# A change to a kernel

A Trainium2 kernel in Tile. Each change is traced through the code before it is run; then its result is given, and at the end why.

## The inputs

From the reference program:

~~~python
D_MODEL = 2048
BATCH = 1
SEQ = 256
DEPTH = 1
N_MEM = 256
HEAD_DIM = 128
N_ATTN_HEADS = 8
ATTN_WIDTH = N_ATTN_HEADS * HEAD_DIM
CONV_CH = D_MODEL // 2
MIX_WIDTH = ATTN_WIDTH + CONV_CH
IN_WIDTH = 3 * ATTN_WIDTH + 2 * CONV_CH
CONV_K = 31
MOBA_BLOCK = 256
MOBA_TOPK = 3
Q_CHUNK = 64
N_BUCKETS = 32
MAX_DISTANCE = 2048
N_CROSS_HEADS = 4
CROSS_HEAD_DIM = 128
CROSS_WIDTH = N_CROSS_HEADS * CROSS_HEAD_DIM
D_FF = 4 * D_MODEL
EPS = 1e-6
kernel_name = "hybrid_moba_conformer_xattn_block"
_drawn_inputs = setup_inputs
def setup_inputs(seed: int = 0) -> dict:
    key = jax.random.key(seed)
    ks = jax.random.split(key, 24)
    f32 = jnp.float32
    nrm = lambda k, shape, s: jax.random.normal(k, shape, f32) * s
    gain = lambda k, shape: 1.0 + 0.02 * jax.random.normal(k, shape, f32)
    L = DEPTH
    return {
        "x": jax.random.normal(ks[0], (BATCH, SEQ, D_MODEL), f32),
        "mem": jax.random.normal(ks[1], (BATCH, N_MEM, D_MODEL), f32),
        "g_mix": gain(ks[2], (L, D_MODEL)),
        "w_in": nrm(ks[3], (L, D_MODEL, IN_WIDTH), D_MODEL ** -0.5),
        "conv_w": nrm(ks[4], (L, CONV_K, CONV_CH), CONV_K ** -0.5),
        "conv_b": nrm(ks[5], (L, CONV_CH), 0.02),
        "conv_ln_g": gain(ks[6], (L, CONV_CH)),
        "conv_ln_b": nrm(ks[7], (L, CONV_CH), 0.02),
        "w_out": nrm(ks[8], (L, MIX_WIDTH, D_MODEL), MIX_WIDTH ** -0.5),
        "rel_bias": nrm(ks[9], (N_BUCKETS, N_ATTN_HEADS), 0.5),
        "g_cross": gain(ks[10], (L, D_MODEL)),
        "g_mem": gain(ks[11], (L, D_MODEL)),
        "wq_c": nrm(ks[12], (L, D_MODEL, CROSS_WIDTH), D_MODEL ** -0.5),
        "wk_c": nrm(ks[13], (L, D_MODEL, CROSS_WIDTH), D_MODEL ** -0.5),
        "wv_c": nrm(ks[14], (L, D_MODEL, CROSS_WIDTH), D_MODEL ** -0.5),
        "wo_c": nrm(ks[15], (L, CROSS_WIDTH, D_MODEL), CROSS_WIDTH ** -0.5),
        "g_mlp": gain(ks[16], (L, D_MODEL)),
        "w1": nrm(ks[17], (L, D_MODEL, D_FF), D_MODEL ** -0.5),
        "w2": nrm(ks[18], (L, D_FF, D_MODEL), D_FF ** -0.5),
        "g_final": gain(ks[19], (D_MODEL,)),
    }
def setup_inputs(seed=0):
    import zlib
    import numpy as np
    out = dict(_drawn_inputs(seed))
    spreads = {}
    factors = {'g_mix': 5.311,
     'conv_b': 3.026,
     'conv_ln_g': 5.439,
     'conv_ln_b': 6.724,
     'g_cross': 8.0,
     'g_mem': 8.0,
     'g_mlp': 10.147,
     'g_final': 8.443}
    for name, (base, spread) in spreads.items():
        noise = np.random.default_rng([zlib.crc32(name.encode()), seed]).standard_normal(out[name].shape)
        drawn = base * np.exp(spread * noise) if base else spread * noise
        out[name] = __import__('jax').numpy.asarray(drawn.astype(out[name].dtype))
    for name, factor in factors.items():
        out[name] = (out[name] * factor).astype(out[name].dtype)
    return out
~~~

## The kernel

This version passes the check below.

~~~python
import math
from contextlib import ExitStack
import concourse.bass as bass
import concourse.tile as tile
from concourse import mybir
from concourse.masks import make_identity
from concourse._compat import with_exitstack
F32 = mybir.dt.float32
F32R = mybir.dt.float32r
AF = mybir.ActivationFunctionType
OP = mybir.AluOpType
AX = mybir.AxisListType
P = 128
T = 256
D = 2048
KT = D // P
CONV_CH = 1024
CONV_K = 31
N_HEADS = 8
N_CROSS = 4
N_BUCKETS = 32
MAX_DISTANCE = 2048
EPS = 1e-6
SCALE = 128 ** -0.5
MASK = -1.0e30
U0, V0, QK0, MK0, MV0, WOUT0, WQ0, WO0, MLP0, NSTEP = 0, 16, 24, 40, 44, 48, 64, 68, 72, 200
G_MIX, G_CROSS, G_MEM, G_MLP, CB, LG, LB, CW = 0, 16, 32, 48, 64, 72, 80, 88
NPAR = CW + 8 * CONV_K
RAW_BUFS = 4
SPLIT_BUFS = 3
AHEAD = 2
WOUT_ORDER = [(0, 0), (1, 0), (2, 0), (0, 1), (1, 1), (2, 1), (3, 0), (3, 1)]
STEP_US = 5.25
PARTED = {2: (3, 7, 11), 6: (24, 28, 32), 24: (3, 7, 11), 50: (3, 7, 11), 77: (24, 28, 32),
          104: (3, 7, 11), 136: (3, 7, 11), 168: (3, 7, 11)}
WARM = 14
ROOM = 128
ACT_SHIFT = (0, 0, 96, 96)
S_SHIFT = {"a0": 32, "a1": 32, "c0": 96, "c1": 96}
MIX_STEP = 16
def bucket(d):
    half = N_BUCKETS // 2
    if d < half:
        return d
    b = half + int(math.log(d / half) / math.log(MAX_DISTANCE / half) * (N_BUCKETS - half))
    return min(b, N_BUCKETS - 1)
class Metered:
    def __init__(self, eng):
        self.eng, self.at = eng, 0.0
    def __getattr__(self, name):
        op = getattr(self.eng, name)
        def issue(out, *args, **kw):
            self.at += 0.12 + 1.05e-3 * out.free_size()
            return op(out, *args, **kw)
        return issue
class Bank:
    def __init__(self, ap):
        self.ap = ap
        self.begun = False
@with_exitstack
def tile_hybrid_block(ctx: ExitStack, tc: tile.TileContext, xT, memT, w, par, rel, gfin, out):
    nc = tc.nc
    act, dve, pool, pe = nc.scalar, Metered(nc.vector), nc.gpsimd, nc.tensor
    ctx.enter_context(tc.manual_schedule())
    sb = ctx.enter_context(tc.tile_pool(name="sb", bufs=1))
    ps = ctx.enter_context(tc.tile_pool(name="ps", bufs=1, space=bass.MemoryType.PSUM))
    dr = ctx.enter_context(tc.tile_pool(name="dr", bufs=1, space=bass.MemoryType.DRAM))
    count = [0]
    def nm(s):
        count[0] += 1
        return f"{s}_{count[0]}"
    def ring(shape=(P, 512)):
        return sb.tile(list(shape), F32, tag="ring", name=nm("ring"), bufs=7)
    def small():
        return sb.tile([P, 16], F32, tag="small", name=nm("small"), bufs=4)
    def bank(tag):
        return Bank(ps.tile([P, 512], F32, tag=tag, name=nm(tag), bufs={"mm": 4, "cv": 2, "sm": 2}[tag]))
    def mm(bk, o, lhsT, rhs, stop):
        pe.matmul(o, lhsT=lhsT, rhs=rhs, start=not bk.begun, stop=stop, skip_group_check=True)
        bk.begun = True
    def mm3(bk, o, a, b, stop):
        mm(bk, o, a[0], b[0], False)
        mm(bk, o, a[0], b[1], False)
        mm(bk, o, a[1], b[0], stop)
    ident = sb.tile([P, P], F32, name="ident")
    ones = sb.tile([P, P], F32, name="ones")
    part = sb.tile([P, NPAR], F32, name="part")
    rr = sb.tile([P, 16], F32, name="rr")
    def col(base, i):
        return part[:, base + i:base + i + 1]
    hT = [sb.tile([P, 4, T], F32, tag=f"hT{g}", name=f"hT{g}") for g in range(4)]
    raw, wh, wl = {}, {}, {}
    def load(j):
        if j < NSTEP:
            raw[j] = sb.tile([P, 2048], F32, tag="raw", name=f"raw{j}", bufs=RAW_BUFS)
            if j:
                nc.sync.dma_start(raw[j], w[j])
    nc.sync.dma_start(part[:, 0:CB], par[:, 0:CB])
    load(0)
    for i in range(4):
        act.dma_start(hT[0][:, i, :], xT[:, i, :])
        nc.sync.dma_start(raw[0][:, i * 512:(i + 1) * 512], w[0, :, i * 512:(i + 1) * 512])
    for g in range(1, 4):
        nc.sync.dma_start(hT[g], xT[:, 4 * g:4 * g + 4, :])
        load(g)
    nc.sync.dma_start(part[:, CB:], par[:, CB:])
    relt = sb.tile([8, N_BUCKETS], F32, name="relt")
    nc.sync.dma_start(relt, rel)
    pool.memset(ones, 1.0)
    make_identity(nc, ident)
    act.activation(rr[:, 14:15], ones[:, 0:1], AF.Copy)
    warm = bank("sm")
    for i in range(WARM):
        pe.transpose(warm.ap[:, (i % 4) * P:(i % 4 + 1) * P], ones, ident)
    hooks = {}
    def at(place, j, fn, frac=0):
        hooks.setdefault((place, j), []).append((frac, fn))
    def run_hooks(place, j):
        for _, fn in hooks.pop((place, j), []):
            fn()
    def split_tiles(j):
        first = MIX_STEP if V0 <= j < QK0 or MV0 <= j < WOUT0 else 0
        for x, d in (("wh", wh), ("wl", wl)):
            d[j] = sb.tile([P, 2048 + ROOM], F32R, tag=x, name=f"{x}{j}", bufs=SPLIT_BUFS)[:, first:first + 2048]
    def split_high(j):
        if j < NSTEP:
            split_tiles(j)
            act.activation(wh[j], raw[j], AF.Copy)
    def on_pool(j):
        return 8 <= j < WOUT0 and j % 7 == 4
    def split_low(j):
        if j < NSTEP:
            if on_pool(j):
                for i in range(4):
                    s = slice(i * 512, (i + 1) * 512)
                    pool.tensor_sub(wl[j][:, s], raw[j][:, s], wh[j].bitcast(F32)[:, s])
            else:
                dve.tensor_sub(wl[j], raw[j], wh[j].bitcast(F32))
    act_tiles = {}
    def shifted(tag, shift, name=None):
        t = sb.tile([P, 8 * T + ROOM], F32R, tag=tag, name=nm(name or tag))
        return tuple(t[:, shift + i * 4 * T:shift + (i + 1) * 4 * T].rearrange("p (a b) -> p a b", a=4)
                     for i in range(2))
    def new_act(g):
        act_tiles[g] = shifted(f"act{g}", (ACT_SHIFT[g] + MIX_STEP) % ROOM)
    def split_act(g, src, gain, i):
        hi, lo = act_tiles[g]
        c = col(gain, 4 * g + i)
        act.activation(hi[:, i, :], src[:, i, :], AF.Copy, scale=c)
        dve.scalar_tensor_tensor(lo[:, i, :], src[:, i, :], c, hi.bitcast(F32)[:, i, :],
                                 op0=OP.mult, op1=OP.subtract)
    def split_act_group(g, src, gain):
        new_act(g)
        for i in range(4):
            split_act(g, src, gain, i)
    def act_pair(kt):
        hi, lo = act_tiles[kt // 4]
        return hi[:, kt % 4, :], lo[:, kt % 4, :]
    class Stats:
        def __init__(self, n, eps):
            self.n, self.eps, self.acc = n, eps, None
        def add(self, src, eng):
            if self.acc is None:
                self.acc = sb.tile([P, 2, T], F32, tag="acc512", name=nm("acc512"))
                act.activation(self.acc, src, AF.Square)
            else:
                sq = ring((P, 2, T))
                act.activation(sq, src, AF.Square)
                eng.tensor_tensor(self.acc, self.acc, sq, op=OP.add)
        def group(self, src, eng):
            self.add(src[:, 0:2, :], eng)
            self.add(src[:, 2:4, :], eng)
        def fold(self):
            dve.tensor_tensor(self.acc[:, 0, :], self.acc[:, 0, :], self.acc[:, 1, :], op=OP.add)
        def totals(self):
            bk = bank("sm")
            for t in range(2):
                mm(bk, bk.ap[:, t:t + 1], self.acc[:, 0, t * P:(t + 1) * P], ones[:, 0:1], True)
            self.tot = bk.ap
        def chain(self, r):
            rsqrt(self.tot[:, 0:2], r, 2, self.n, self.eps)
    def rsqrt(tot, r, k, n, eps):
        s = small()
        v, y, a = s[:, 0:k], s[:, k:2 * k], s[:, 2 * k:3 * k]
        dve.tensor_scalar(v, tot, 1.0 / n, eps, op0=OP.mult, op1=OP.add)
        act.activation(y, v, AF.Sqrt)
        dve.reciprocal(y, y)
        dve.tensor_tensor(a, v, y, op=OP.mult)
        dve.tensor_tensor(a, a, y, op=OP.mult)
        dve.tensor_scalar(a, a, -0.5, 1.5, op0=OP.mult, op1=OP.add)
        dve.tensor_tensor(r, y, a, op=OP.mult)
    def spread(r):
        bk = bank("sm")
        for t in range(2):
            pe.transpose(bk.ap[:, t * P:(t + 1) * P], r[:, t:t + 1].to_broadcast([P, P]), ident)
        rb = sb.tile([P, T], F32, tag="Rb", name=nm("Rb"), bufs=2)
        act.copy(rb, bk.ap[:, :T])
        return rb
    def twice(rb):
        return rb.unsqueeze(1).to_broadcast([P, 2, T])
    def pair(ap):
        return ap.rearrange("p (a b) -> p a b", a=2)
    r_x, r_m, r_ln, r_1, r_2, rs_1 = (rr[:, 2 * i:2 * i + 2] for i in range(6))
    dram_rev = dr.tile([8, P * 383], F32, name="dram_rev")
    bias = sb.tile([P, 8, T], F32, tag="acc0", name="bias")
    def make_bias():
        rev = sb.tile([P, 2, T + CONV_K - 1], F32, tag="hp", name="rev", bufs=4)
        rev = rev.rearrange("p a b -> p (a b)")[0:8, 0:512]
        pool.memset(rev[:, 0:384], MASK)
        d = 0
        while d < T:
            e = d
            while e + 1 < T and bucket(e + 1) == bucket(d):
                e += 1
            b = bucket(d)
            pool.tensor_copy(rev[:, 255 - e:256 - d], relt[:, b:b + 1].to_broadcast([8, e - d + 1]))
            d = e + 1
        return rev
    def spread_bias():
        act.dma_start(dram_rev.rearrange("h (p j) -> h p j", p=P),
                      rev[:, 0:383].unsqueeze(1).to_broadcast([8, P, 383]))
    def load_bias():
        nc.sync.dma_start(bias, bass.AP(tensor=dram_rev.tensor, offset=dram_rev.offset + 127,
                                        ap=[[382, P], [P * 383, 8], [1, T]]))
    pe_units = {}
    def weight_stationary(j, banks, kg, acts, kts=4, cols=512, last=None):
        units = []
        nf = cols // P
        for i in range(kts):
            def unit(i=i):
                for m in range(nf):
                    s = slice(i * cols + m * P, i * cols + (m + 1) * P)
                    bk = banks[m // 2]
                    o = bk.ap[:, (m % 2) * T:(m % 2 + 1) * T]
                    hi, lo = acts(kg * 4 + i)
                    h, l = wh[j][:, s], wl[j][:, s]
                    for n, (a, b) in enumerate(((h, hi), (h, lo), (l, hi))):
                        stop = last and i == kts - 1 and n == 2
                        if 3 * (nf * i + m) + n in PARTED.get(j, ()):
                            mm(bk, o[:, 0:64], a, b[:, 0:64], False)
                            mm(bk, o[:, 64:], a, b[:, 64:], stop)
                        else:
                            mm(bk, o, a, b, stop)
            units.append(unit)
        return units
    def act_stationary(j, banks, kg, acts, last, ts=(0, 1), kts=4):
        units = []
        for i in range(kts):
            def unit(i=i):
                hi, lo = acts(kg * 4 + i)
                for t in ts:
                    s = slice(t * P, (t + 1) * P)
                    c = slice(i * 512, (i + 1) * 512)
                    mm3(banks[t], banks[t].ap, (hi[:, s], lo[:, s]), (wh[j][:, c], wl[j][:, c]),
                        last and i == kts - 1)
            units.append(unit)
        return units
    def block(j0, n, kind, acts, evac, place="pre", lag=0, tag="mm"):
        banks = []
        def open_banks():
            banks.extend([bank(tag), bank(tag)])
        for k in range(n):
            def make(k=k):
                if k == 0:
                    open_banks()
                return kind(j0 + k, banks, k, acts, last=(k == n - 1))
            pe_units[j0 + k] = make
        at(place, j0 + n + lag, lambda: evac(banks))
    st_x = Stats(D, EPS)
    RB = {}
    def split_both(j, g):
        new_act(g)
        split_tiles(j)
        for i in range(4):
            s = slice(i * 512, (i + 1) * 512)
            split_act(g, hT[g], G_MIX, i)
            act.activation(wh[j][:, s], raw[j][:, s], AF.Copy)
            dve.tensor_sub(wl[j][:, s], raw[j][:, s], wh[j].bitcast(F32)[:, s])
    split_both(0, 0)
    split_both(1, 1)
    for g in range(4):
        at("late", 2 + g // 2, lambda g=g: st_x.group(hT[g], dve))
    at("late", 4, st_x.fold)
    at("mid", 5, st_x.totals, 3)
    at("mid", 5, lambda: st_x.chain(r_x), 3)
    def spread_x():
        RB["x"] = spread(r_x)
        RB["qk"] = sb.tile([P, 2, T], F32, name="RbS")
        act.activation(RB["qk"][:, 0, :], RB["x"], AF.Copy, scale=SCALE)
        act.copy(RB["qk"][:, 1, :], RB["x"])
    at("mid", 6, spread_x, 1)
    background = []
    hp = {}
    csum = [None]
    def conv_ops(i):
        cv = [None]
        def begin():
            cv[0] = [bank("cv").ap[:, 0:T], bank("cv").ap[:, 0:T]]
        def tap(c, j):
            if c == 0 and j == 0:
                begin()
            src = hp[i][:, c, j:j + T]
            wc = col(CW, (2 * i + c) * CONV_K + j)
            if j == 0:
                dve.tensor_scalar(cv[0][c], src, wc, None, op0=OP.mult)
            else:
                dve.scalar_tensor_tensor(cv[0][c], src, wc, cv[0][c], op0=OP.mult, op1=OP.add)
        def evac():
            for c in range(2):
                act.activation(hp[i][:, c, CONV_K - 1:], cv[0][c], AF.Identity, bias=col(CB, 2 * i + c))
            done = hp[i][:, :, CONV_K - 1:]
            if i == 1:
                csum[0] = sb.tile([P, 2, T], F32, tag="acc512", name="csum")
                pool.tensor_add(csum[0], hp[0][:, :, CONV_K - 1:], done)
            elif i > 1:
                pool.tensor_add(csum[0], csum[0], done)
            return True
        for j in range(CONV_K):
            for c in range(2):
                background.append(lambda c=c, j=j: tap(c, j))
        background.append(evac)
    def evac_u(i, banks):
        hp[i] = sb.tile([P, 2, T + CONV_K - 1], F32, tag="hp", name=f"hp{i}", bufs=4)
        pool.memset(hp[i][:, :, 0:CONV_K - 1], 0.0)
        for c in range(2):
            t = ring((P, 2, T))
            dve.tensor_tensor(t, pair(banks[c].ap), twice(RB["x"]), op=OP.mult)
            act.activation(t[:, 1, :], t[:, 1, :], AF.Sigmoid)
            pool.tensor_mul(hp[i][:, c, CONV_K - 1:], t[:, 0, :], t[:, 1, :])
        conv_ops(i)
    for i in range(4):
        block(U0 + 4 * i, 4, weight_stationary, act_pair, lambda b, i=i: evac_u(i, b), lag=3 if i == 0 else 0)
    memraw = []
    st_m = Stats(D, EPS)
    MIX = ["a0", "a1", "c0", "c1"]
    def load_mem():
        for g in range(4):
            if g % 2 == 0:
                both = sb.tile([P, 8 * T + ROOM], F32, tag=f"mix{MIX[2 + g // 2]}", name=f"mem{g}")
            t = both[:, (g % 2) * 4 * T:(g % 2 + 1) * 4 * T].rearrange("p (a b) -> p a b", a=4)
            nc.sync.dma_start(t, memT[:, 4 * g:4 * g + 4, :])
            memraw.append(t)
    rev = make_bias()
    at("early", 8, spread_bias)
    at("early", 20, load_bias)
    at("early", 5, load_mem)
    for g in range(4):
        at("pre", 8 + g, lambda g=g: st_m.group(memraw[g], pool))
    at("late", 13, st_m.fold)
    at("mid", 15, st_m.totals, 2)
    at("mid", 15, lambda: st_m.chain(r_m), 2)
    def spread_m():
        RB["m"] = spread(r_m)
    at("mid", 16, spread_m, 2)
    for g in range(4):
        at("pre", (38, 39, 40, 42)[g], lambda g=g: split_act_group(g, memraw[g], G_MEM))
    vv = [None]
    def evac_v(b, banks):
        if b == 0:
            vv[0] = sb.tile([P, 2, 1024], F32, tag="acc1", name="vv")
        for t in range(2):
            act.activation(vv[0][:, t, b * 512:(b + 1) * 512], banks[t].ap, AF.Copy, scale=r_x[:, t:t + 1])
    for b in range(2):
        block(V0 + 4 * b, 4, act_stationary, act_pair, lambda bk, b=b: evac_v(b, bk))
    mix = {}
    def mix_tiles(key):
        if key not in mix:
            mix[key] = shifted(f"mix{key}", (S_SHIFT[key] + MIX_STEP) % ROOM)
        return mix[key]
    def evac_split(dst, i, src):
        hi, lo = dst
        act.activation(hi[:, i, :], src, AF.Copy)
        dve.tensor_sub(lo[:, i, :], src, hi.bitcast(F32)[:, i, :])
    def self_attention(b):
        st = {}
        s0 = QK0 + 4 * b + 4
        heads = (2 * b, 2 * b + 1)
        def evac_qk(banks):
            for h, bk in zip(heads, banks):
                st["qk", h] = ring((P, 2, T))
                dve.tensor_tensor(st["qk", h], pair(bk.ap), RB["qk"], op=OP.mult)
        def scores():
            for h in heads:
                bk = bank("sm")
                q, k = st["qk", h][:, 0, :], st["qk", h][:, 1, :]
                mm(bk, bk.ap[:, 0:P], q[:, 0:P], k[:, 0:P], True)
                mm(bk, bk.ap[:, P:3 * P], q[:, P:T], k, True)
                st["s", h] = bk.ap
        def softmax_a():
            for h in heads:
                pr, s = ring(), small()
                st["p", h], st["z", h] = pr, s
                for t, (lo, hi), bs in ((0, (0, P), bias[:, h, P:T]), (1, (P, 3 * P), bias[:, h, :])):
                    dve.tensor_tensor_reduce(pr[:, lo:hi], in0=st["s", h][:, lo:hi], in1=bs, scale=1.0,
                                             scalar=MASK, op0=OP.add, op1=OP.max, accum_out=s[:, t:t + 1])
                dve.tensor_scalar(s[:, 2:4], s[:, 0:2], -1.0, None, op0=OP.mult)
        def softmax_b():
            for h in heads:
                pr, s = st["p", h], st["z", h]
                for t, (lo, hi) in ((0, (0, P)), (1, (P, 3 * P))):
                    act.activation(pr[:, lo:hi], pr[:, lo:hi], AF.Exp, bias=s[:, 2 + t:3 + t],
                                   accum_out=s[:, 4 + t:5 + t])
        def softmax_c():
            for h in heads:
                pr, s = st["p", h], st["z", h]
                dve.reciprocal(s[:, 6:8], s[:, 4:6])
                for t, (lo, hi) in ((0, (0, P)), (1, (P, 3 * P))):
                    act.activation(pr[:, lo:hi], pr[:, lo:hi], AF.Copy, scale=s[:, 6 + t:7 + t])
        def transposes():
            for h in heads:
                bk = bank("sm")
                for i in range(3):
                    pe.transpose(bk.ap[:, i * P:(i + 1) * P], st["p", h][:, i * P:(i + 1) * P], ident)
                st["t", h] = ring()
                act.copy(st["t", h][:, 0:3 * P], bk.ap[:, 0:3 * P])
        def values():
            for h in heads:
                bk = bank("sm")
                c = slice(h * P, (h + 1) * P)
                mm(bk, bk.ap[:, 0:T], vv[0][:, 0, c], st["t", h][:, 0:T], False)
                mm(bk, bk.ap[:, P:T], vv[0][:, 1, c], st["t", h][:, T:3 * P], True)
                st["o", h] = bk.ap[:, 0:T]
        def evac_o():
            for h in heads:
                evac_split(mix_tiles(MIX[h // 4]), h % 4, st["o", h])
        block(QK0 + 4 * b, 4, weight_stationary, act_pair, evac_qk, place="early")
        at("post", s0, scores)
        at("pre", s0 + 1, softmax_a)
        at("late", s0 + 1, softmax_b)
        at("late", s0 + 1, softmax_c)
        at("mid", s0 + 4, transposes, 2)
        at("post", s0 + 4, values)
        at("pre", s0 + 5, evac_o)
    for b in range(4):
        self_attention(b)
    kv = [None, None, None]
    def evac_mk(banks):
        kvt = sb.tile([P, 2048], F32, tag="acc1", name="kvt")
        kv[0] = kvt[:, 0:1024].rearrange("p (a b) -> p a b", a=4)
        kv[1] = kvt[:, 1024:2048].rearrange("p (a b) -> p a b", a=2)
        for n in range(2):
            dve.tensor_tensor(kv[0][:, 2 * n:2 * n + 2, :], pair(banks[n].ap), twice(RB["m"]), op=OP.mult)
    def evac_mv(banks):
        for t in range(2):
            act.activation(kv[1][:, t, :], banks[t].ap, AF.Copy, scale=r_m[:, t:t + 1])
    block(MK0, 4, weight_stationary, act_pair, evac_mk)
    block(MV0, 4, act_stationary, act_pair, evac_mv)
    ln = {}
    st_c = Stats(CONV_CH, EPS)
    def body(i):
        return hp[i][:, :, CONV_K - 1:]
    def ln_mean():
        while background:
            background.pop(0)()
        bk = bank("sm")
        for i in range(2):
            mm(bk, bk.ap[:, 0:T], ones, csum[0][:, i, :], i == 1)
        ln["mean"] = bk.ap[:, 0:T]
    def ln_center():
        m = sb.tile([P, T], F32, tag="Rb", name="mean", bufs=2)
        act.activation(m, ln["mean"], AF.Copy, scale=-1.0 / CONV_CH)
        for i in range(4):
            dve.tensor_tensor(body(i), body(i), twice(m), op=OP.add)
        ln["sq"] = [sb.tile([P, 2, T], F32, tag="acc512", name="lnacc")] + [ring((P, 2, T)) for _ in range(3)]
        for i in range(4):
            act.activation(ln["sq"][i], body(i), AF.Square)
    def ln_sum():
        st_c.acc = ln["sq"][0]
        for i in range(1, 4):
            dve.tensor_tensor(st_c.acc, st_c.acc, ln["sq"][i], op=OP.add)
        st_c.fold()
    def ln_scale(i):
        y = body(i)
        dve.tensor_tensor(y, y, twice(RB["ln"]), op=OP.mult)
        sg, z = ring((P, 2, T)), ring((P, 2, T))
        for c in range(2):
            ct = 2 * i + c
            act.activation(sg[:, c, :], y[:, c, :], AF.Sigmoid, scale=col(LG, ct), bias=col(LB, ct))
            act.activation(z[:, c, :], y[:, c, :], AF.Identity, scale=col(LG, ct), bias=col(LB, ct))
        ln[i] = sg, z
    def ln_silu(i):
        sg, z = ln[i]
        dve.tensor_tensor(z, z, sg, op=OP.mult)
        hi, lo = mix_tiles(MIX[2 + i // 2])
        s = slice(2 * (i % 2), 2 * (i % 2) + 2)
        act.activation(hi[:, s, :], z, AF.Copy)
        dve.tensor_sub(lo[:, s, :], z, hi.bitcast(F32)[:, s, :])
    LN0 = 46
    at("mid", LN0, ln_mean, 2)
    at("post", LN0, ln_center)
    at("late", LN0 + 1, ln_sum)
    at("mid", LN0 + 2, st_c.totals, 3)
    at("mid", LN0 + 2, lambda: st_c.chain(r_ln), 3)
    def spread_ln():
        RB["ln"] = spread(r_ln)
    at("mid", LN0 + 3, spread_ln, 2)
    for i in range(4):
        at("pre", LN0 + 4 + i, lambda i=i: ln_scale(i))
        at("late", LN0 + 4 + i, lambda i=i: ln_silu(i))
    st_1 = Stats(D, EPS)
    def mix_pair(half):
        def acts(kt):
            t = mix[MIX[2 * half + kt // 4]]
            return t[0][:, kt % 4, :], t[1][:, kt % 4, :]
        return acts
    def add_residual(g, banks):
        for n in range(2):
            d = hT[g][:, 2 * n:2 * n + 2, :]
            dve.tensor_tensor(d, pair(banks[n].ap), d, op=OP.add)
    wout_banks = {}
    j = WOUT0
    for b, half in WOUT_ORDER:
        for kg in range(2):
            def make(j=j, b=b, half=half, kg=kg):
                if half == 0 and kg == 0:
                    wout_banks[b] = [bank("cv" if b == 2 else "mm"), bank("cv" if b == 2 else "mm")]
                return weight_stationary(j, wout_banks[b], kg, mix_pair(half), last=half == 1 and kg == 1)
            pe_units[j] = make
            j += 1
        if half == 1:
            def evac(b=b):
                add_residual(b, wout_banks[b])
                split_act_group(b, hT[b], G_CROSS)
                st_1.group(hT[b], dve if b == 3 else pool)
                if b == 3:
                    st_1.fold()
            at("early" if b == 3 else "pre", j, evac)
    at("post", WQ0, st_1.totals)
    def chain_1():
        st_1.chain(r_1)
        dve.tensor_scalar(rs_1, r_1, SCALE, None, op0=OP.mult)
    at("early", WQ0 + 1, chain_1)
    cx = {}
    cx_o = []
    def wq_units(h):
        def make():
            bk = cx["bank", h] = bank("cv")
            o = bk.ap[:, 0:T]
            j = WQ0 + h
            def unit(g):
                def go():
                    for i in range(4):
                        kt = 4 * g + i
                        s = slice(kt * P, (kt + 1) * P)
                        mm3(bk, o, (wh[j][:, s], wl[j][:, s]), act_pair(kt), kt == KT - 1)
                return go
            return [unit(g) for g in range(4)]
        return make
    def cx_q(h):
        cx["q", h] = ring()
        dve.tensor_copy(cx["q", h][:, 0:T], cx["bank", h].ap[:, 0:T])
    def cx_s(h):
        bk = bank("sm")
        for t in range(2):
            mm(bk, bk.ap[:, t * T:(t + 1) * T], cx["q", h][:, t * P:(t + 1) * P], kv[0][:, h, :], True)
        s, pr = small(), ring((P, 2, T))
        cx["p", h], cx["z", h] = pr, s
        sc = pair(bk.ap)
        dve.tensor_reduce(s[:, 0:2], sc, axis=AX.X, op=OP.max)
        dve.scalar_tensor_tensor(s[:, 2:4], s[:, 0:2], -1.0, rs_1, op0=OP.mult, op1=OP.mult)
        for t in range(2):
            act.activation(pr[:, t, :], sc[:, t, :], AF.Exp, bias=s[:, 2 + t:3 + t], scale=rs_1[:, t:t + 1],
                           accum_out=s[:, 4 + t:5 + t])
        dve.reciprocal(s[:, 6:8], s[:, 4:6])
        for t in range(2):
            dve.tensor_scalar(pr[:, t, :], pr[:, t, :], s[:, 6 + t:7 + t], None, op0=OP.mult)
    def cx_t(h):
        bk = bank("sm")
        for m in range(2):
            for t in range(2):
                pe.transpose(bk.ap[:, m * T + t * P:m * T + (t + 1) * P], cx["p", h][:, t, m * P:(m + 1) * P], ident)
        cx["t", h] = ring((P, 2, T))
        act.copy(cx["t", h], pair(bk.ap))
    def cx_v(h):
        bk = bank("sm")
        for m in range(2):
            mm(bk, bk.ap[:, 0:T], kv[1][:, m, h * P:(h + 1) * P], cx["t", h][:, m, :], m == 1)
        cx["o", h] = bk.ap[:, 0:T]
    def cx_e(h):
        if not cx_o:
            mix.clear()
            cx_o.append(mix_tiles("a0"))
        evac_split(cx_o[0], h, cx["o", h])
    for h in range(N_CROSS):
        pe_units[WQ0 + h] = wq_units(h)
        at("early", WQ0 + h + 1, lambda h=h: cx_q(h))
        if h < 3:
            at("mid", WQ0 + h + 1, lambda h=h: cx_s(h), 3 if h == 0 else 2)
        if h < 2:
            at("mid", WQ0 + h + 2, lambda h=h: cx_t(h), 2)
            at("post", WQ0 + h + 2, lambda h=h: cx_v(h))
            at("early", WQ0 + h + 3, lambda h=h: cx_e(h))
    wo_banks = {}
    st_2 = Stats(D, EPS)
    def wo_split0():
        both = [sb.tile([P, 8 * T + ROOM], F32R, tag=f"mix{k}", name=nm("wo0")) for k in ("a1", "c0")]
        mix_hi = [t[:, S_SHIFT[k]:S_SHIFT[k] + 1024] for t, k in zip(both, ("a1", "c0"))]
        mix_lo = [t[:, S_SHIFT[k] + 1024:S_SHIFT[k] + 2048] for t, k in zip(both, ("a1", "c0"))]
        cx["wo0"] = (mix_hi, mix_lo)
        for i in range(2):
            s = slice(i * 1024, (i + 1) * 1024)
            act.activation(mix_hi[i], raw[WO0][:, s], AF.Copy)
        for i in range(2):
            s = slice(i * 1024, (i + 1) * 1024)
            dve.tensor_sub(mix_lo[i], raw[WO0][:, s], mix_hi[i].bitcast(F32))
    def wo_unit(b, k):
        def go():
            if b not in wo_banks:
                wo_banks[b] = [bank("cv" if b == 2 else "mm"), bank("cv" if b == 2 else "mm")]
            banks = wo_banks[b]
            rhs = (cx_o[0][0][:, k, :], cx_o[0][1][:, k, :])
            for m in range(4):
                if b == 0:
                    s = slice((k % 2) * 512 + m * P, (k % 2) * 512 + (m + 1) * P)
                    lhs = (cx["wo0"][0][k // 2][:, s], cx["wo0"][1][k // 2][:, s])
                else:
                    s = slice(k * 512 + m * P, k * 512 + (m + 1) * P)
                    lhs = (wh[WO0 + b][:, s], wl[WO0 + b][:, s])
                bk = banks[m // 2]
                mm3(bk, bk.ap[:, (m % 2) * T:(m % 2 + 1) * T], lhs, rhs, k == 3)
        return go
    U = wo_unit
    wo_plan = {
        68: [lambda: cx_t(2), U(0, 0), lambda: cx_s(3), U(0, 1), lambda: cx_v(2), U(1, 0), lambda: cx_e(2)],
        69: [U(1, 1), lambda: cx_t(3), U(0, 2), lambda: cx_v(3), U(1, 2), lambda: cx_e(3)],
        70: [U(0, 3), U(1, 3), U(2, 0), U(2, 1)],
        71: [U(2, 2), U(2, 3), U(3, 0), U(3, 1), U(3, 2), U(3, 3)],
    }
    for jj, plan in wo_plan.items():
        pe_units[jj] = lambda plan=plan: plan
    def wo_split(b):
        split_act_group(b, hT[b], G_MLP)
    def wo_add(b):
        add_residual(b, wo_banks[b])
    def wo_turn():
        wo_add(0)
        split(71)
        wo_add(1)
        wo_split(0)
        split(72)
    at("post", 70, wo_turn)
    at("early", 72, lambda: wo_split(1))
    at("early", 73, lambda: wo_add(2))
    at("early", 73, lambda: wo_split(2))
    at("early", 74, lambda: wo_add(3))
    at("early", 74, lambda: wo_split(3))
    at("late", 72, lambda: st_2.group(hT[0], pool))
    at("late", 73, lambda: st_2.group(hT[1], pool))
    at("late", 73, lambda: st_2.group(hT[2], pool))
    at("late", 74, lambda: st_2.group(hT[3], dve))
    at("late", 75, st_2.fold)
    at("mid", 76, st_2.totals, 2)
    at("mid", 76, lambda: st_2.chain(r_2), 2)
    def spread_2():
        RB["2"] = spread(r_2)
    at("mid", 77, spread_2, 1)
    sT = {}
    acc = []
    ssq = sb.tile([P, 32], F32, name="ssq")
    gb = []
    def evac_w1(b, banks):
        sT[b] = shifted(f"mix{MIX[b]}", S_SHIFT[MIX[b]], f"s{b}")
        for n in range(2):
            y, s = ring((P, 2, T)), ring((P, 2, T))
            d = slice(2 * n, 2 * n + 2)
            dve.scalar_tensor_tensor(y, pair(banks[n].ap), 0.0, twice(RB["2"]), op0=OP.max, op1=OP.mult)
            act.activation(s, y, AF.Square)
            act.activation(sT[b][0][:, d, :], y, AF.Square)
            dve.tensor_sub(sT[b][1][:, d, :], s, sT[b][0].bitcast(F32)[:, d, :])
    def s_pair(kt):
        hi, lo = sT[kt // 4]
        return hi[:, kt % 4, :], lo[:, kt % 4, :]
    def transpose_h(t, g):
        if not acc:
            acc.extend(sb.tile([P, D], F32, tag=f"acc{i}", name=f"acc{i}") for i in range(2))
        bk = bank("sm")
        for i in range(4):
            pe.transpose(bk.ap[:, i * P:(i + 1) * P], hT[g][:, i, t * P:(t + 1) * P], ident)
        act.copy(acc[t][:, g * 512:(g + 1) * 512], bk.ap)
    for t in range(2):
        for g in range(4):
            at("mid", MLP0 + 17 + 4 * g + t, lambda t=t, g=g: transpose_h(t, g), 2)
    def load_gfin():
        for c in range(4):
            gt = sb.tile([P, 512], F32, tag=f"hT{c}", name=f"gb{c}")
            nc.sync.dma_start(gt, gfin[c * 512:(c + 1) * 512].partition_broadcast(P))
            gb.append(gt)
    at("early", MLP0 + 40, load_gfin)
    def acc_add(t, cb, bk):
        d = acc[t][:, cb * 512:(cb + 1) * 512]
        dve.tensor_tensor(d, bk.ap, d, op=OP.add)
    def acc_square(t, cb):
        d = acc[t][:, cb * 512:(cb + 1) * 512]
        act.activation(ring(), d, AF.Square, accum_out=ssq[:, 8 * t + cb:8 * t + cb + 1])
    def prepare_gain():
        for g in gb:
            pool.tensor_scalar(g, g, -0.5, None, op0=OP.mult)
    at("late", MLP0 + 44, prepare_gain)
    def finish(t, bk):
        st = small()
        part_, v, y, a = (st[:, i:i + 1] for i in range(4))
        r = rr[:, 12 + t:13 + t]
        rows = slice(t * P, (t + 1) * P)
        dve.tensor_reduce(v, ssq[:, 8 * t:8 * t + 3], axis=AX.X, op=OP.add)
        dve.tensor_scalar(part_, v, 1.0 / D, EPS, op0=OP.mult, op1=OP.add)
        ends = [acc[t][:, 1536 + i * T:1536 + (i + 1) * T] for i in range(2)]
        for i, d in enumerate(ends):
            dve.tensor_tensor(d, bk.ap[:, i * T:(i + 1) * T], d, op=OP.add)
        for i, d in enumerate(ends):
            act.activation(ring()[:, 0:T], d, AF.Square, accum_out=ssq[:, 8 * t + 3 + i:8 * t + 4 + i])
            pool.tensor_mul(d, d, gb[3][:, i * T:(i + 1) * T])
        for i in range(2):
            dve.scalar_tensor_tensor(part_ if i == 0 else v, ssq[:, 8 * t + 3 + i:8 * t + 4 + i], 1.0 / D, part_,
                                     op0=OP.mult, op1=OP.add)
        act.activation(y, v, AF.Sqrt)
        dve.reciprocal(y, y)
        dve.scalar_tensor_tensor(a, v, y, y, op0=OP.mult, op1=OP.mult)
        dve.scalar_tensor_tensor(r, a, -3.0, y, op0=OP.add, op1=OP.mult)
        for lo, hi, on_act in ((0, 256, False), (1280, 1664, True), (256, 768, False), (1664, 2048, True),
                               (768, 1280, False)):
            d = acc[t][:, lo:hi]
            if on_act:
                act.activation(d, d, AF.Copy, scale=r)
                act.dma_start(out[rows, lo:hi], d)
            else:
                dve.tensor_scalar(d, d, r, None, op0=OP.mult)
                nc.sync.dma_start(out[rows, lo:hi], d)
    def last_units(jc, banks):
        units = []
        for half in range(2):
            o = banks[1].ap[:, half * T:(half + 1) * T]
            for kg in (2, 3):
                def unit(half=half, kg=kg, o=o):
                    for i in range(4):
                        hi, lo = s_pair(kg * 4 + i)
                        c = slice(i * 512 + half * T, i * 512 + (half + 1) * T)
                        mm3(banks[1], o, (hi[:, P:], lo[:, P:]), (wh[jc + kg][:, c], wl[jc + kg][:, c]),
                            kg == 3 and i == 3)
                units.append(unit)
        return units
    for q in range(4):
        j0 = MLP0 + 32 * q
        for b in range(4):
            block(j0 + 4 * b, 4, weight_stationary, act_pair, lambda bk, b=b: evac_w1(b, bk),
                  lag=2 if q == b == 0 else 0)
        for cb in range(4):
            jc = j0 + 16 + 4 * cb
            if q == 3 and cb == 3:
                banks = []
                def first(kg, jc=jc):
                    def make():
                        if kg == 0:
                            banks.extend([bank("mm"), bank("mm")])
                        return act_stationary(jc + kg, banks, kg, s_pair, False)
                    return make
                pe_units[jc] = first(0)
                pe_units[jc + 1] = first(1)
                pe_units[jc + 2] = lambda jc=jc: (
                    act_stationary(jc + 2, banks, 2, s_pair, False, ts=(0,))
                    + act_stationary(jc + 3, banks, 3, s_pair, True, ts=(0,)))
                pe_units[jc + 3] = lambda jc=jc: last_units(jc, banks)
                at("pre", jc + 3, lambda: finish(0, banks[0]))
                at("post", jc + 3, lambda: finish(1, banks[1]))
                continue
            def evac_w2(banks, q=q, cb=cb):
                for t in range(2):
                    acc_add(t, cb, banks[t])
                    if q == 3:
                        acc_square(t, cb)
                        d = acc[t][:, cb * 512:(cb + 1) * 512]
                        pool.tensor_mul(d, d, gb[cb])
            block(jc, 4, act_stationary, s_pair, evac_w2)
    def fill(until):
        while background and dve.at + 0.4 < until:
            if background.pop(0)():
                break
    def split(j):
        if j == WO0:
            wo_split0()
        elif j < 4:
            split_both(j, j)
        else:
            split_high(j)
            split_low(j)
    DELAYED = {70: 68, 71: 70, 72: 70, 73: 71}
    for j in range(NSTEP):
        start = STEP_US * j
        dve.at = max(dve.at, start)
        run_hooks("early", j)
        if j + AHEAD + 2 < NSTEP and j + AHEAD + 2 not in raw:
            load(j + AHEAD + 2)
        k = j + AHEAD
        if k < 4 or k == WO0:
            split(k)
            run_hooks("pre", j)
        else:
            if k not in DELAYED:
                split_high(k)
            run_hooks("pre", j)
            if on_pool(k):
                fill(start + STEP_US + 0.2)
            else:
                fill(start + 2.4)
                dve.at = max(dve.at, start + 1.9)
            if k not in DELAYED:
                split_low(k)
        run_hooks("late", j)
        fill(start + STEP_US + 0.2)
        units = pe_units[j]()
        mids = sorted(hooks.pop(("mid", j), []), key=lambda x: x[0])
        for i, u in enumerate(units):
            while mids and mids[0][0] <= i:
                mids.pop(0)[1]()
            u()
        for _, fn in mids:
            fn()
        run_hooks("post", j)
        for k, place in DELAYED.items():
            if place == j and k not in wh:
                split(k)
    assert not hooks, list(hooks)
def weight_chunks(np, w_in, wk, wv, w_out, wq, wo, w1, w2):
    chunks = []
    def put(cols, rows):
        a = cols[rows]
        chunks.append(a.reshape(-1, P, a.shape[1]).transpose(1, 0, 2).reshape(P, 2048))
    def rows(g):
        return slice(g * 512, (g + 1) * 512)
    for i in range(4):
        c = np.concatenate([w_in[:, base + ct * P:base + (ct + 1) * P]
                            for ct in (2 * i, 2 * i + 1) for base in (3072, 4096)], axis=1)
        for g in range(4):
            put(c, rows(g))
    for b in range(2):
        for g in range(4):
            put(w_in[:, 2048 + b * 512:2048 + (b + 1) * 512], rows(g))
    for b in range(4):
        c = np.concatenate([w_in[:, base + h * P:base + (h + 1) * P]
                            for h in (2 * b, 2 * b + 1) for base in (0, 1024)], axis=1)
        for g in range(4):
            put(c, rows(g))
    for c in (wk, wv):
        for g in range(4):
            put(c, rows(g))
    for b, half in WOUT_ORDER:
        for g in range(2):
            put(w_out[:, b * 512:(b + 1) * 512], rows(2 * half + g))
    for h in range(N_CROSS):
        put(wq[:, h * P:(h + 1) * P], slice(None))
    for b in range(4):
        put(wo[:, b * 512:(b + 1) * 512], slice(None))
    for q in range(4):
        for b in range(4):
            for g in range(4):
                put(w1[:, q * 2048 + b * 512:q * 2048 + (b + 1) * 512], rows(g))
        for cb in range(4):
            for g in range(4):
                put(w2[:, cb * 512:(cb + 1) * 512], rows(4 * q + g))
    return np.stack(chunks)
def kernel(**inputs):
    import numpy as np
    import concourse.bacc as bacc
    from concourse.bass_utils import run_bass_kernel_spmd
    a = {k: np.asarray(v) for k, v in inputs.items()}
    def features(v):
        return np.ascontiguousarray(v.reshape(T, KT, P).transpose(2, 1, 0))
    def cols(v):
        return v.reshape(-1, P).T
    conv_w = a["conv_w"][0].reshape(CONV_K, 8, P).transpose(2, 1, 0).reshape(P, 8 * CONV_K)
    host = {
        "xT": features(a["x"][0]),
        "memT": features(a["mem"][0]),
        "w": weight_chunks(np, a["w_in"][0], a["wk_c"][0], a["wv_c"][0], a["w_out"][0], a["wq_c"][0],
                           a["wo_c"][0], a["w1"][0], a["w2"][0]),
        "par": np.ascontiguousarray(np.concatenate(
            [cols(a["g_mix"][0]), cols(a["g_cross"][0]), cols(a["g_mem"][0]), cols(a["g_mlp"][0]),
             cols(a["conv_b"][0]), cols(a["conv_ln_g"][0]), cols(a["conv_ln_b"][0]), conv_w], axis=1)),
        "rel": np.ascontiguousarray(a["rel_bias"].T),
        "gfin": np.ascontiguousarray(a["g_final"]),
    }
    nc = bacc.Bacc("TRN2", target_bir_lowering=False, num_devices=1, dynamic_dma_scratch_size=1024)
    arrays, args = {}, []
    for name, v in host.items():
        arrays[f"in_{name}_dram"] = v
        args.append(nc.dram_tensor(f"in_{name}_dram", v.shape, mybir.dt.from_np(v.dtype), kind="ExternalInput").ap())
    args.append(nc.dram_tensor("out_0_dram", (T, D), F32, kind="ExternalOutput").ap())
    with tile.TileContext(nc) as tc:
        tile_hybrid_block(tc, *args)
    r = run_bass_kernel_spmd(nc, [arrays], core_ids=[0])
    return r.results[0]["out_0_dram"].reshape(1, T, D)
~~~

## The check

Each version is built for the chip and then run in the instruction-level simulator with its race detector on. The run must end, and the outputs must be finite and agree with the reference within bounds. A version can fail by a data race, a semaphore race, a deadlock, NaN or inf, wrong values, a read of memory that it has not written, or a refusal by the build. The simulator fills memory that was never written with NaN and refuses most reads of bytes that still belong to an earlier tile. Tile gives a tile its slot at its first write; tiles of one tag take their slots in the order in which the code first writes them, while other ready work may be reordered; a deadlock over slots is found when the kernel is built.

## Change 1, to the kernel above

~~~diff
--- before.py
+++ after.py
@@ -116,7 +116,7 @@
     def at(place, j, fn, frac=0):
         hooks.setdefault((place, j), []).append((frac, fn))
     def run_hooks(place, j):
-        for _, fn in hooks.pop((place, j), []):
+        for _, fn in sorted(hooks.pop((place, j), []), key=lambda x: x[0]):
             fn()
     def split_tiles(j):
         first = MIX_STEP if V0 <= j < QK0 or MV0 <= j < WOUT0 else 0
@@ -415,7 +415,7 @@
                 act.copy(st["t", h][:, 0:3 * P], bk.ap[:, 0:3 * P])
         def values():
             for h in heads:
-                bk = bank("sm")
+                bk = bank("cv")
                 c = slice(h * P, (h + 1) * P)
                 mm(bk, bk.ap[:, 0:T], vv[0][:, 0, c], st["t", h][:, 0:T], False)
                 mm(bk, bk.ap[:, P:T], vv[0][:, 1, c], st["t", h][:, T:3 * P], True)
@@ -429,7 +429,7 @@
         at("late", s0 + 1, softmax_b)
         at("late", s0 + 1, softmax_c)
         at("mid", s0 + 4, transposes, 2)
-        at("post", s0 + 4, values)
+        at("post", s0 + 4, values, 1)
         at("pre", s0 + 5, evac_o)
     for b in range(4):
         self_attention(b)
~~~

### Trace

1. The diff, hunk by hunk.
 - `run_hooks` now sorts its list by `x[0]`, the frac. It touches the order of "early", "pre", "late" and "post" hooks.
 - `values` takes `bank("cv")` in place of `bank("sm")`: two [P, 512] F32 PSUM tiles per call, one bank each. `bank` gives tag cv 2 slots, sm 2 and mm 4, eight banks in all, so the PSUM space does not change.
 - `at("post", s0 + 4, values, 1)` gives that hook frac 1.

2. Does the sort move anything else? The other nonzero fracs belong to "mid" hooks, which the main loop pops itself. Python's sort is stable, so frac-0 hooks keep their order. Only `values` moves, and only behind other post hooks of its step.

3. Where does it move? `s0 = 28 + 4b`, so `values` runs at post 32, 36, 40, 44, and `scores` at post 28, 32, 36, 40. At post 32, `values` of b=0 was registered first. It now follows `scores` of b=1, which reads `st["qk", h]` written by `evac_qk` at early 32. `values` reads `st["t", h]`, written by `transposes` at mid 32. Post 36 and 40 are alike, and 44 has no `scores`. Both producers come earlier in the code, so the swap closes.

4. Are the operands still right on a cv bank? `mm` starts with `start=not bk.begun`, so the first matmul over 0:T clears the bits. The second adds on P:T and overwrites nothing needed. `evac_o` reads `bk.ap[:, 0:T]`. Shapes and accumulation hold, and an fp32 VectorE or ScalarE read of PSUM is allowed.

5. Who else holds cv? `begin` in `conv_ops` does `cv[0] = [bank("cv").ap[:, 0:T], bank("cv").ap[:, 0:T]]`, taking both slots. Tap j=0 writes them, and taps 1..30 read and rewrite them on the vector engine. `evac` reads them last, on the scalar engine. A conv block thus owns the whole tag for 62 taps plus `evac`. `wout_banks[2]`, `wq_units` and `wo_banks[2]` come only after `ln_mean` at step 46 has drained `background`.

6. Is a conv block open at a `values` step? A tap costs 0.12 + 0.00105·256 = 0.389 µs on the meter; the split-low of 2048 columns costs 2.27. A plain step of 5.25 leaves 2.98 µs, about 7.7 taps. Steps 9, 16, 23 and 30 put split-low on Pool (k = 11, 18, 25, 32) and gain about 6 taps each.
 - First trips: `evac_u(0)` runs at pre 7, and conv 0 begins in the fills of step 7.
 - Through step 32: 26 steps give about 199 + 23 = 222 taps at most. `evac_u` (4 × 1.3 µs), `evac_qk`, softmax and the chains take roughly 12 µs, some 30 taps, and each `evac` breaks out of a fill. About 180 to 192 remain, close to 186, the end of conv 2.
 - Through step 36: about 30 more, some 205 to 220 of 248, well inside conv 3 (taps 187 to 248).

7. The estimate for step 32 does not separate conv 2 from conv 3, or from the short gap between them. Step 36 is not near an edge: even 30 plain steps at 7.7 plus 23 give 254 before any deduction, and the deductions exceed 35 taps. So at least post 36, and probably post 32, opens its cv tiles while both slots are held by a half-finished convolution.

8. What happens then? The first `values` matmul is the first write of a new cv tile, so it waits for the release of the older conv tile, which needs that conv's remaining taps and its `evac`. Those are issued in later fills. At step 37, `run_hooks("pre", j)` runs `evac_o` before the next fill. It issues `act.activation(hi[:, i, :], src, AF.Copy)` and `dve.tensor_sub(lo[:, i, :], src, ...)`, both needing the `values` result. The remaining taps stand behind that subtraction on the vector queue, and `evac` behind the copy on the scalar queue. The Trainium skill's PSUM page calls these two queues strict FIFO.

9. Could the order bend to free it? `ctx.enter_context(tc.manual_schedule())` asks for the written order; its implementation is not printed. Under that order the cycle closes: values matmul → slot release → taps → `evac_o` subtraction → values matmul. The former sm tiles had no such owner, since their readers were issued before later users.

10. Remaining places: with b=2 and b=3, posts 40 and 44 may find the background drained or still open, which adds nothing. Data hazards on the cv bank are ordered by Tile's slot waits, so no race precedes this.

11. Weighing: the reordering of hooks is harmless, and the new cv tiles are legal operands. The fault is the two-slot tag already held across steps by the convolution, meeting an in-order consumer. It is met when slots are assigned during the build. The only doubts are the scheduler's freedom and a chance alignment with gaps, which step 36 makes unlikely. The forecast is a deadlock.

Verdict before the run: it deadlocks (chance of passing: 4 in 100).

### Result

The version deadlocked.

~~~text
DeadlockException: Deadlock detected!
Tile raw39_2386 (needed by I-2387, InstDMACopy from kernel.py::97) is waiting for a slot of tag 'raw' of pool 'sb' (bufs=4); all of that tag's slots are held by raw35_2090, raw36_2156, raw37_2244, raw38_2324.
Tile cv_80_2238 (needed by I-2239, InstMatmult from kernel.py::79) is waiting for a slot of tag 'cv' of pool 'ps' (bufs=2); all of that tag's slots are held by cv_70_2165, cv_71_2166.
If the tiles on a line above must be live at the same time, raise bufs= for their tag or give some of them another tag.
  line 887, in kernel: with tile.TileContext(nc) as tc:
~~~

## Trying a fix

Steps 5 to 8 found it: cv_80_2238 is the first `values` tile at post 32, and cv_70_2165 and cv_71_2166, created after raw36_2156, are the convolution's pair. `values` needs two banks free at its post step; mm has them, while sm now holds unread scores.

~~~diff
--- before.py
+++ after.py
@@ -416,5 +416,5 @@
         def values():
             for h in heads:
-                bk = bank("cv")
+                bk = bank("mm")
                 c = slice(h * P, (h + 1) * P)
                 mm(bk, bk.ap[:, 0:T], vv[0][:, 0, c], st["t", h][:, 0:T], False)
~~~

At posts 32, 36, 40 and 44 the open projection block holds two of the four mm banks. The previous pair was read by `evac_qk` or `evac_mk` earlier in the step, so `values` gets two. `evac_o` reads them at the next pre, long before the next block opens. The PSUM total stays at eight banks. The remaining risk is a wait hidden behind the new order of `scores` and `values`; its sm and ring users show no cycle. Chance of passing: 94 in 100.

The patched version deadlocked.

~~~text
DeadlockException: Deadlock detected!
Tile kvt_3062 (needed by I-3063, InstTensorTensor from kernel.py::54) is waiting for a slot of tag 'acc1' of pool 'sb' (bufs=1); all of that tag's slots are held by vv_1456.
Tile mm_130_3117 (needed by I-3118, InstMatmult from kernel.py::79) is waiting for a slot of tag 'mm' of pool 'ps' (bufs=4); all of that tag's slots are held by mm_108_2775, mm_109_2776, mm_124_3079, mm_125_3080.
Tile raw51_3210 (needed by I-3211, InstDMACopy from kernel.py::97) is waiting for a slot of tag 'raw' of pool 'sb' (bufs=4); all of that tag's slots are held by raw47_2996, raw48_3057, raw49_3123, raw50_3163.
If the tiles on a line above must be live at the same time, raise bufs= for their tag or give some of them another tag.
  line 887, in kernel: with tile.TileContext(nc) as tc:
~~~

### A second try, on top of the first

The first fault is gone, as the cv line no longer appears; the first patch fell short at the last `values`, whose use of mm closes another cycle. kvt_3062 waits for vv_1456: `evac_mk` writes it at pre 44, but `values` of b=3 reads `vv` last, at post 44. That call needs mm_130_3117. The slots are held by the MV0 pair mm_124_3079 and mm_125_3080, opened in step 44, and by mm_108_2775 and mm_109_2776, the MK0 pair that `evac_mk` has not read. `raw51` only queues behind. The forecast wrongly counted that pair as read. A repair can give this one call banks that do not depend on `evac_mk`. No `scores` hook exists at post 44, so sm is free once `transposes` is copied; b=0 to 2 keep mm.

~~~diff
--- before.py
+++ after.py
@@ -416,5 +416,5 @@
         def values():
             for h in heads:
-                bk = bank("mm")
+                bk = bank("mm" if b < 3 else "sm")
                 c = slice(h * P, (h + 1) * P)
                 mm(bk, bk.ap[:, 0:T], vv[0][:, 0, c], st["t", h][:, 0:T], False)
~~~

At post 44 the two sm banks come from `transposes`, whose copies sit on ScalarE and need nothing from `kvt`. `values` then runs, `vv` is released, and `evac_mk` frees the MK0 pair. `evac_o` at pre 45 frees sm before `ln_mean` at mid 46. At posts 32, 36 and 40 `evac_qk` writes only ring tiles, so mm still has two free banks. A later wait hidden by this one is the remaining risk; no tile count changes after step 45. Chance of passing: 94 in 100.

The patched version passed the check.

The pass confirms that mm serves `values` at posts 32, 36 and 40, where it now follows `scores`, and sm at 44, where no `scores` runs. It was not run on a chip. The patch cures the fault for the check but gives up the move off sm for b=3. The first try's "sm now holds unread scores" is false at post 44, where no `scores` runs. Another place is `kvt`'s single acc1 slot; a tag of its own was not tried.

## Why change 1 failed

The rule is that a tile's first write waits for a slot, so what frees the slot must not stand behind that tile's reader on an in-order engine. It comes from the messages and from the code's order under `manual_schedule()`. The passing kernel was protected by tag and order together: `values` wrote its sm tiles before `scores`, so no wait of `values` led back to `evac_o`.

Returning every call to sm while keeping the swap would, by the code, close another circle: at post 32 `values` would need the slots of `scores`, whose reader `softmax_a` runs at pre 33 behind `evac_o` on the vector queue. No run tested that version.

The second fault follows the same rule across two tags. A reader that frees PSUM slots may also write a tile of a one-slot tag. Then the last user of that tag's older tile must not need those PSUM slots. At post 44 `values` was that last user.

On a chip. The build stops while the instructions are being ordered, so no program exists and nothing reaches a chip.

The trace in hindsight. The forecast was right. Steps 5 and 8 decided it. Step 7 was certain only of post 36 and called post 32 probable; the message settles it at post 32, so the circle of step 8 formed four steps earlier, with the `evac_o` of step 33. The last sentence of step 9 is false: before the change, post 32 opened the `values` sm tiles and then those of `scores`, and `evac_o`, which reads the first pair, came only at pre 33. That wait was harmless because `evac_o` needs nothing behind those `scores` matmuls. Step 9 rested on `manual_schedule()` keeping the written order, whose implementation is not printed; the deadlocks bear that out. The trace did not follow the raw tag, and it did not list that `values` of b=3 must finish before `evac_mk` can write `kvt`. The first try closed a circle through that dependence. It remains in the patched version, where `values` of b=3 no longer waits for `evac_mk`.

To carry over. When a tile is moved to another tag, or its first write is moved in the order, check who holds that tag's slots at each step where the tile is opened, and whether the holder's remaining instructions stand behind the new tile's readers or wait, through another tag's slot, for the new tile's own work.
